# A change to a kernel

A Trainium2 kernel in Tile. Each change is traced through the code before it is run; then its result is given, and at the end why.

## The reference

~~~python
import jax, jax.numpy as jnp
from jax import lax
import numpy as np
D_MODEL = 1024
BATCH = 1
SEQ = 2048
DEPTH = 1
HEAD_DIM = 64
N_HEADS_FOX = D_MODEL // (2 * HEAD_DIM)
N_HEADS_SB = D_MODEL // (2 * HEAD_DIM)
D_FOX = N_HEADS_FOX * HEAD_DIM
D_SB = N_HEADS_SB * HEAD_DIM
D_MIX = D_FOX + D_SB
N_IN = 3 * D_FOX + 3 * D_SB + N_HEADS_FOX
BLOCK_Q = 128
D_FF = int(round(8 * D_MODEL / 3 / 64)) * 64
CONV_WIDTH = 3
N_MOD = 6
EPS = 1e-6
kernel_name = 'hybrid_fox_stickbreaking_convffn_adaln'
def rms_norm(x, g):
    xf = x.astype(jnp.float32)
    y = xf * lax.rsqrt(jnp.mean(xf * xf, axis=-1, keepdims=True) + EPS)
    return (y * g.astype(jnp.float32)).astype(x.dtype)
def split_heads(t, n_heads):
    B, S, _ = t.shape
    return t.reshape(B, S, n_heads, HEAD_DIM).transpose(0, 2, 1, 3)
def head_rms_norm(o, g):
    B, H, S, Dh = o.shape
    o = o.transpose(0, 2, 1, 3)
    return rms_norm(o, g.reshape(H, Dh)).reshape(B, S, H * Dh)
def to_blocks(t):
    B, H, S = t.shape[:3]
    nb = S // BLOCK_Q
    t = t.reshape((B, H, nb, BLOCK_Q) + t.shape[3:])
    return jnp.moveaxis(t, 2, 0)
def from_blocks(t):
    nb, B, H, bq, Dh = t.shape
    return jnp.moveaxis(t, 0, 2).reshape(B, H, nb * bq, Dh)
def forgetting_attention(q, k, v, log_f):
    S = q.shape[2]
    scale = HEAD_DIM ** -0.5
    F = jnp.cumsum(log_f.astype(jnp.float32), axis=-1)
    kpos = jnp.arange(S)
    nb = S // BLOCK_Q
    def one_block(args):
        i, q_blk, F_blk = args
        qpos = i * BLOCK_Q + jnp.arange(BLOCK_Q)
        s = jnp.einsum('bhqd,bhkd->bhqk', q_blk, k, preferred_element_type=jnp.float32) * scale
        s = s + F_blk[..., None] - F[:, :, None, :]
        causal = kpos[None, :] <= qpos[:, None]
        s = jnp.where(causal, s, -jnp.inf)
        p = jax.nn.softmax(s, axis=-1)
        return jnp.einsum('bhqk,bhkd->bhqd', p.astype(v.dtype), v)
    out = lax.map(one_block, (jnp.arange(nb), to_blocks(q), to_blocks(F)))
    return from_blocks(out)
def stick_breaking_attention(q, k, v):
    S = q.shape[2]
    scale = HEAD_DIM ** -0.5
    kpos = jnp.arange(S)
    nb = S // BLOCK_Q
    def one_block(args):
        i, q_blk = args
        qpos = i * BLOCK_Q + jnp.arange(BLOCK_Q)
        z = jnp.einsum('bhqd,bhkd->bhqk', q_blk, k, preferred_element_type=jnp.float32) * scale
        strict = kpos[None, :] < qpos[:, None]
        log_one_minus_beta = jnp.where(strict, jax.nn.log_sigmoid(-z), 0.0)
        rest = lax.cumsum(log_one_minus_beta, axis=3, reverse=True) - log_one_minus_beta
        log_a = jax.nn.log_sigmoid(z) + rest
        a = jnp.where(strict, jnp.exp(log_a), 0.0)
        return jnp.einsum('bhqk,bhkd->bhqd', a.astype(v.dtype), v)
    out = lax.map(one_block, (jnp.arange(nb), to_blocks(q)))
    return from_blocks(out)
def causal_depthwise_conv(u, w, b):
    C = u.shape[-1]
    y = lax.conv_general_dilated(
        u, w.astype(u.dtype).reshape(CONV_WIDTH, 1, C),
        window_strides=(1,), padding=[(CONV_WIDTH - 1, 0)],
        dimension_numbers=('NWC', 'WIO', 'NWC'), feature_group_count=C)
    return y + b.astype(u.dtype)
def setup_inputs(seed: int = 0) -> dict:
    key = jax.random.key(seed)
    ks = jax.random.split(key, 16)
    L, D = DEPTH, D_MODEL
    f32 = jnp.float32
    def nrm(k, shape, s):
        return jax.random.normal(k, shape, f32) * s
    return {
        'x': nrm(ks[0], (BATCH, SEQ, D), 1.0),
        'c': nrm(ks[1], (BATCH, D), 1.0),
        'w_ada': nrm(ks[2], (L, D, N_MOD * D), D ** -0.5),
        'b_ada': nrm(ks[3], (L, N_MOD * D), 0.02),
        'g_attn': 1.0 + nrm(ks[4], (L, D), 0.02),
        'w_in': nrm(ks[5], (L, D, N_IN), D ** -0.5),
        'b_fgate': 2.0 + nrm(ks[6], (L, N_HEADS_FOX), 0.5),
        'g_out_fox': 1.0 + nrm(ks[7], (L, D_FOX), 0.02),
        'g_out_sb': 1.0 + nrm(ks[8], (L, D_SB), 0.02),
        'w_out': nrm(ks[9], (L, D_MIX, D), D_MIX ** -0.5),
        'g_mlp': 1.0 + nrm(ks[10], (L, D), 0.02),
        'w_up': nrm(ks[11], (L, D, 2 * D_FF), D ** -0.5),
        'conv_w': nrm(ks[12], (L, CONV_WIDTH, 2 * D_FF), CONV_WIDTH ** -0.5),
        'conv_b': nrm(ks[13], (L, 2 * D_FF), 0.02),
        'w_down': nrm(ks[14], (L, D_FF, D), D_FF ** -0.5),
        'g_final': 1.0 + nrm(ks[15], (D,), 0.02),
    }
def reference(x, c, w_ada, b_ada, g_attn, w_in, b_fgate, g_out_fox, g_out_sb, w_out,
              g_mlp, w_up, conv_w, conv_b, w_down, g_final):
    sizes = [D_FOX, D_FOX, D_FOX, D_SB, D_SB, D_SB]
    offsets = np.cumsum(sizes).tolist()
    for l in range(DEPTH):
        mod = jax.nn.silu(c) @ w_ada[l] + b_ada[l]
        shift_a, scale_a, gate_a, shift_m, scale_m, gate_m = [
            m[:, None, :] for m in jnp.split(mod, N_MOD, axis=-1)]
        h = rms_norm(x, g_attn[l]) * (1.0 + scale_a) + shift_a
        proj = h @ w_in[l]
        q_f, k_f, v_f, q_s, k_s, v_s, f_logit = jnp.split(proj, offsets, axis=-1)
        log_f = jax.nn.log_sigmoid((f_logit + b_fgate[l]).astype(jnp.float32))
        o_fox = forgetting_attention(split_heads(q_f, N_HEADS_FOX), split_heads(k_f, N_HEADS_FOX),
                                     split_heads(v_f, N_HEADS_FOX), log_f.transpose(0, 2, 1))
        o_sb = stick_breaking_attention(split_heads(q_s, N_HEADS_SB), split_heads(k_s, N_HEADS_SB),
                                        split_heads(v_s, N_HEADS_SB))
        mix = jnp.concatenate([head_rms_norm(o_fox, g_out_fox[l]),
                               head_rms_norm(o_sb, g_out_sb[l])], axis=-1)
        x = x + gate_a * (mix @ w_out[l])
        h = rms_norm(x, g_mlp[l]) * (1.0 + scale_m) + shift_m
        u = causal_depthwise_conv(h @ w_up[l], conv_w[l], conv_b[l])
        u_gate, u_val = jnp.split(u, 2, axis=-1)
        x = x + gate_m * ((jax.nn.silu(u_gate) * u_val) @ w_down[l])
    return rms_norm(x, g_final)
_drawn_inputs = setup_inputs
def setup_inputs(seed=0):
    import zlib
    import numpy as np
    out = dict(_drawn_inputs(seed))
    spreads = {}
    factors = {'g_attn': 4.805,
     'g_out_fox': 7.924,
     'g_out_sb': 7.462,
     'g_mlp': 4.529,
     'conv_b': 5.551,
     'g_final': 2.85}
    for name, (base, spread) in spreads.items():
        noise = np.random.default_rng([zlib.crc32(name.encode()), seed]).standard_normal(out[name].shape)
        drawn = base * np.exp(spread * noise) if base else spread * noise
        out[name] = __import__('jax').numpy.asarray(drawn.astype(out[name].dtype))
    for name, factor in factors.items():
        out[name] = (out[name] * factor).astype(out[name].dtype)
    return out
~~~

## The kernel

This version passes the check below. Parts that the changes do not touch are left out, as marked.

~~~python
from contextlib import ExitStack
import concourse.bass as bass
import concourse.tile as tile
from concourse import mybir
from concourse._compat import with_exitstack
from concourse.masks import make_identity
F32 = mybir.dt.float32
F32R = mybir.dt.float32r
BF16 = mybir.dt.bfloat16
AF = mybir.ActivationFunctionType
ALU = mybir.AluOpType
PSUM = bass.MemoryType.PSUM
DRAM = bass.MemoryType.DRAM
P = 128
S = 2048
D = 1024
KT = D // P
HD = 64
NH = 8
NPAIR = 8
TB = 512
NTB = S // TB
DFF = 2752
NFULL = DFF // P
REST = DFF - NFULL * P
EPS = 1e-6
BIG = 1e30
@with_exitstack
def kernel_body(ctx: ExitStack, tc: tile.TileContext, x, c, w_ada, b_ada, g_attn, w_in, b_fgate,
                      g_out_fox, g_out_sb, w_out, g_mlp, w_up, conv_w, conv_b, w_down, g_final, out):
    nc = tc.nc
    x, out = x[0], out[0]
    w_ada, w_in, w_out, w_up, conv_w, w_down = w_ada[0], w_in[0], w_out[0], w_up[0], conv_w[0], w_down[0]
    def f(t):
        return t.bitcast(F32)
    def split(hi, lo, src, lo_engine=None):
        nc.scalar.activation(hi, src, AF.Copy)
        (lo_engine or nc.gpsimd).tensor_sub(lo, src, f(hi))
    const = ctx.enter_context(tc.tile_pool(name="const", bufs=1))
    dram = ctx.enter_context(tc.tile_pool(name="dram", bufs=1, space=DRAM))
    hs = [[dram.tile([P, 2, TB], F32, name=f"hs{t}_{k}") for k in range(KT)] for t in range(NTB)]
    os_ = [[dram.tile([P, TB], F32, name=f"os{p}_{t}") for t in range(NTB)] for p in range(NPAIR)]
    h2s = [dram.tile([P, 2, 2 * TB], F32, name=f"h2s{k}") for k in range(KT)]
    wos = [dram.tile([P, 2, D], F32, name=f"wos{k}") for k in range(KT)]
    x1s = [dram.tile([P, D], F32, name=f"x1s{t}") for t in range(S // P)]
    zs = [dram.tile([NH, TB], F32, name=f"zs{t}") for t in range(NTB)]
    fs = dram.tile([NH, S], F32, name="fs")
    rstd = [dram.tile([2 * NPAIR, TB], F32, name=f"rstd{t}") for t in range(NTB)]
    gate_m = dram.tile([P, D], F32, name="gate_m")
    ident = const.tile([P, P], F32, name="ident")
    make_identity(nc, ident)
    identb = const.tile([P, P], BF16, name="identb")
    make_identity(nc, identb)
    ones = const.tile([P, P], F32, name="ones")
    nc.vector.memset(ones, 1.0)
    masks = {}
    for kind, base in (("sb", -1), ("fox", 0)):
        m = masks[kind] = const.tile([P, P], BF16, name=f"mask_{kind}")
        nc.vector.memset(m, 0.0)
        nc.gpsimd.affine_select(out=m, in_=m, pattern=[[-1, P]], base=base, channel_multiplier=1,
                                compare_op=ALU.is_ge, fill=BIG)
    headsel = const.tile([P, 2], F32, name="headsel")
    nc.vector.memset(headsel, 0.0)
    nc.vector.memset(headsel[0:HD, 0:1], 1.0)
    nc.vector.memset(headsel[HD:P, 1:2], 1.0)
    var = [const.tile([P, 4, 2 * NPAIR], F32, name=f"var{t}") for t in range(NTB)]
    epsc = const.tile([P, 1], F32, name="epsc")
    nc.vector.memset(epsc, EPS)
    cols = const.tile([P, P], F32, name="cols")
    conv = const.tile([P, 4, 2 * NFULL + 1], F32, name="conv")
    cs = const.tile([P, KT], F32, name="cs")
    mod_a = const.tile([P, 2, KT], F32, name="mod_a")
    mod_m = const.tile([P, 2, KT], F32, name="mod_m")
    wf = [const.tile([P, KT, NH], F32R, name=f"wf{i}") for i in range(2)]
    bf_c = const.tile([NH, 1], F32, name="bf_c")
    R_C, R_GA, R_GM, R_GF, R_GS, R_BA = 0, 8, 16, 24, 28, 32
    def rms_scale(pool, xts, tag):
        n = len(xts)
        ss = pool.tile([P, n], F32, name=f"ss_{tag}", bufs=4)
        junk = pool.tile([P, D], BF16, name=f"junk_{tag}", bufs=1)
        for i, xt in enumerate(xts):
            nc.scalar.activation(junk, xt, AF.Square, accum_out=ss[:, i:i + 1])
        nc.scalar.activation(ss, ss, AF.Sqrt, bias=epsc, scale=1.0 / D)
        nc.vector.reciprocal(ss, ss)
        return ss
    def modulate(pool, pst, xts, mod, dest, done, tag, lo_engine=None, affine_dve=False):
        r = rms_scale(pool, xts, tag)
        n = len(xts) * P
        for i, xt in enumerate(xts):
            nc.vector.tensor_scalar_mul(xt, xt, r[:, i:i + 1])
        yield
        hs_ = []
        for kt in range(KT):
            ps = pst()
            for i, xt in enumerate(xts):
                nc.tensor.transpose(ps[:, i * P:(i + 1) * P], xt[:, kt * P:(kt + 1) * P], ident)
            hf = pool.tile([P, n], F32, name=f"hf_{tag}", bufs=2)
            if affine_dve:
                nc.vector.tensor_scalar(hf, ps[:, :n], mod[:, 0, kt:kt + 1], mod[:, 1, kt:kt + 1], ALU.mult, ALU.add)
            else:
                nc.scalar.activation(hf, ps[:, :n], AF.Identity, scale=mod[:, 0, kt:kt + 1], bias=mod[:, 1, kt:kt + 1])
            h = dest(kt)
            split(h[:, 0], h[:, 1], hf, lo_engine)
            hs_.append(h)
            if kt:
                done(kt - 1, hs_[kt - 1])
            yield
        done(KT - 1, hs_[-1])
        yield
    def drain(g):
        for _ in g:
            pass
    def interleave(main, n, fillers):
        live = [[g, k, 0] for g, k in fillers if g is not None]
        for i, _ in enumerate(main):
            tick()
            for e in live:
                while e[2] < (i + 1) * e[1] / n:
                    e[2] += 1
                    if next(e[0], StopIteration) is StopIteration:
                        e[2] = 1 << 30
        for e in live:
            while e[2] < e[1] and next(e[0], StopIteration) is not StopIteration:
                e[2] += 1
    pools = {}
    def open_pool(name, side=None, space=None):
        st = pools[name] = ExitStack()
        kw = dict(space=space) if space is not None else {}
        return st.enter_context(tc.tile_pool(name=name, bufs=1, side=side, reuse_waits="tile", **kw))
    def close_pool(*names):
        for name in names:
            pools.pop(name).close()
    psb = open_pool("psb", space=PSUM)
    psa = open_pool("psa", side="right", space=PSUM)
    sl_ = open_pool("sl")
    sb = open_pool("sb", side="right")
    px = open_pool("px", side="right")
    sm = open_pool("mod", side="right")
    def bank(pool, tag, bufs):
        return pool.tile([P, 512], F32, name=f"ps_{tag}", tag=tag, bufs=bufs)
    pj = lambda: bank(psa, "pj", 2)
    qk = lambda: bank(psb, "qk", 2)
    pt = lambda: bank(psb, "pt", 3)
    pv = lambda: bank(psb, "pv", 1)
    def load_x(tb):
        xts = [px.tile([P, D], F32, name="xt", tag="xt", bufs=4) for _ in range(TB // P)]
        for i, xt in enumerate(xts):
            nc.sync.dma_start(xt, x[tb * TB + i * P:tb * TB + (i + 1) * P, :])
        return xts
    def h_tile():
        return sl_.tile([P, 2, TB], F32R, name="hp", bufs=10)
    def wide():
        return f(h_tile()).rearrange("p a n -> p (a n)")
    NR = R_BA + 6 * KT
    rows = sm.tile([NR, P], F32, name="rows")
# ... lines 156 to 158 left out
    b = pv()
    nc.tensor.transpose(b[:, :NR], rows, ident[:NR, :NR])
    nc.vector.tensor_copy(cols[:, :NR], b[:, :NR])
    nc.scalar.activation(cs, cols[:, R_C:R_C + KT], AF.Silu)
    acc = [pj(), pj(), qk(), qk()]
    wsum0 = sm.tile([P, D], F32, name="wsum0")
    for kt in range(KT):
        w = [wide() if kt < 5 else sm.tile([P, D], F32, name="wa", bufs=6) for _ in range(2)]
        for i in range(2):
            nc.sync.dma_start(w[i], w_ada[kt * P:(kt + 1) * P, i * D:(i + 1) * D])
        for g in range(2):
            nc.tensor.matmul(acc[g][0:1, :], cs[:, kt:kt + 1], w[0][:, g * 512:(g + 1) * 512],
                             start=kt == 0, stop=kt == KT - 1)
        if kt == 0:
            nc.vector.tensor_scalar_mul(wsum0, w[1], cs[:, 0:1])
        else:
            nc.vector.scalar_tensor_tensor(wsum0, w[1], cs[:, kt:kt + 1], wsum0, ALU.mult, ALU.add)
    for g in range(2):
        nc.tensor.matmul(acc[2 + g][0:1, :], ones[:, 0:1], wsum0[:, g * 512:(g + 1) * 512], start=True, stop=True)
    xt0 = load_x(0)
    row = sm.tile([1, 2 * D], F32, name="row")
    for g in range(4):
        if g % 2:
            nc.vector.tensor_copy(row[:, g * 512:(g + 1) * 512], acc[g][0:1, :])
        else:
            nc.scalar.activation(row[:, g * 512:(g + 1) * 512], acc[g][0:1, :], AF.Copy)
    row16 = sm.tile([2 * KT, P], F32, name="row16")
    nc.sync.dma_start(row16, row)
    b = pv()
    nc.tensor.transpose(b[:, :2 * KT], row16, ident[:2 * KT, :2 * KT])
    nc.vector.tensor_add(mod_a[:, 1], b[:, 0:KT], cols[:, R_BA:R_BA + KT])
    nc.vector.tensor_add(mod_a[:, 0], b[:, KT:2 * KT], cols[:, R_BA + KT:R_BA + 2 * KT])
    nc.vector.scalar_tensor_tensor(mod_a[:, 0], mod_a[:, 0], 1.0, cols[:, R_GA:R_GA + KT], ALU.add, ALU.mult)
    wfr = sm.tile([P, KT, NH], F32, name="wfr")
    nc.sync.dma_start(wfr, w_in[:, 6 * 512:6 * 512 + NH].rearrange("(k p) n -> p k n", p=P))
    split(wf[0], wf[1], wfr)
    nc.sync.dma_start(bf_c, b_fgate.rearrange("o n -> n o"))
    close_pool("mod")
    sx = open_pool("sx", side="right")
    def forget_sums():
        carry = 0.0
        for t in range(NTB):
            z = px.tile([NH, TB], F32, name="fz", tag="hf_a", bufs=2)
            e = px.tile([NH, TB], F32, name="fe", tag="z", bufs=2)
            nc.sync.dma_start(z, zs[t])
            nc.scalar.activation(e, z, AF.Abs)
            nc.scalar.activation(e, e, AF.Exp, scale=-1.0)
            nc.scalar.activation(e, e, AF.Ln, bias=1.0)
            nc.vector.scalar_tensor_tensor(e, z, 0.0, e, ALU.min, ALU.subtract)
            nc.vector.tensor_tensor_scan(z, e, e, carry, ALU.add, ALU.bypass)
            carry = px.tile([NH, 1], F32, name="carry", bufs=2)
            nc.vector.tensor_copy(carry, z[:, TB - 1:TB])
            nc.sync.dma_start(fs[:, t * TB:(t + 1) * TB], z)
    def load_w(kind, p):
        base = (0 if kind == "fox" else 3 * 512) + p * P
        tiles = []
        for kt in range(KT):
            raw = sl_.tile([P, 3, P], F32, name="wraw", bufs=2)
            nc.sync.dma_start(raw, w_in[kt * P:(kt + 1) * P, base:base + 1024 + P].rearrange(
                "p (a n) -> p a n", n=P)[:, 0:9:4, :])
            w = sl_.tile([P, 2, 3, P], F32R, name="w", bufs=8)
            split(w[:, 0], w[:, 1], raw, nc.vector if kind == "sb" else None)
            tiles.append(w)
        return tiles
    def accumulate(acc, n, w, h, kt):
        for i, (a, bb) in enumerate(((0, 0), (0, 1), (1, 0))):
            nc.tensor.matmul(acc, w[kt][:, a, n], h[:, bb], start=kt == 0 and i == 0, stop=kt == KT - 1 and i == 2)
    def finish_proj(aq, ak, w, hts, res):
        Q = sb.tile([P, 2, 2, TB], F32R, name="Q", bufs=2)
        K = sb.tile([P, 2, TB], F32R, name="K", bufs=5)
        V = sb.tile([P, 4, 2, P], F32R, name="V", bufs=5)
        q2 = sl_.tile([P, 2, TB], F32R, name="q2", bufs=2)
        k2 = sl_.tile([P, 2, TB], F32R, name="q2", bufs=2)
        nc.scalar.activation(q2[:, 0], aq, AF.Copy, scale=-HD ** -0.5)
        nc.vector.scalar_tensor_tensor(q2[:, 1], aq, -HD ** -0.5, f(q2[:, 0]), ALU.mult, ALU.subtract)
        for h in range(2):
            for r in range(2):
                nc.sync.dma_start(f(Q[r * HD:(r + 1) * HD, h]), f(q2[h * HD:(h + 1) * HD]))
        split(k2[:, 0], k2[:, 1], ak, nc.vector)
        for h in range(2):
            for r in range(2):
                nc.sync.dma_start(f(K[r * HD:(r + 1) * HD, h]), f(k2[h * HD:(h + 1) * HD, r]))
        yield
        av = pj()
        for kt in range(KT):
            accumulate(av, 2, w, hts[kt], kt)
            if kt % 2:
                yield
        vT = sl_.tile([P, TB], F32, name="vT", tag="f512", bufs=2)
        nc.scalar.activation(vT, av, AF.Copy)
        b = pt()
        for t in range(4):
            nc.tensor.transpose(b[:, t * P:(t + 1) * P], vT[:, t * P:(t + 1) * P], ident)
        bv = b.rearrange("p (t h d) -> p t h d", t=4, h=2)
        split(V[:, :, :, 0:HD], V[:, :, :, HD:P], bv, nc.vector)
        res.append((Q, K, V))
        yield
    def proj(tb, w, res):
        hts = []
        aq, ak = pj(), pj()
        for kt in range(KT):
            h = h_tile()
            nc.sync.dma_start(f(h), hs[tb][kt])
            hts.append(h)
            accumulate(aq, 0, w, h, kt)
            accumulate(ak, 1, w, h, kt)
            yield
        yield from finish_proj(aq, ak, w, hts, res)
    def norm_proj(tb, xts, w, res):
        aq, ak = pj(), pj()
        z = px.tile([NH, TB], F32, name="z", bufs=2)
        hts = []
        def done(kt, h):
            hts.append(h)
            nc.sync.dma_start(hs[tb][kt], f(h))
            b = pt()
            for i, (a, bb) in enumerate(((0, 0), (0, 1), (1, 0))):
                nc.tensor.matmul(b[0:NH], wf[a][:, kt], h[:, bb], start=i == 0, stop=i == 2)
            if kt == 0:
                nc.vector.tensor_scalar_add(z, b[0:NH], bf_c)
            else:
                nc.vector.tensor_add(z, b[0:NH], z)
            accumulate(aq, 0, w, h, kt)
            accumulate(ak, 1, w, h, kt)
        yield from modulate(px, pt, xts, mod_a, lambda kt: h_tile(), done, "a", nc.vector if tb == 0 else None, tb > 0)
        nc.sync.dma_start(zs[tb], z)
        yield from finish_proj(aq, ak, w, hts, res)
        if tb == NTB - 1:
            forget_sums()
    def logits(kind, cw, need, qcols, hl, Q, K, last):
        b = qk()
        nc.tensor.matmul(b[:, :cw], Q[:, hl, 0, qcols], K[:, hl, :cw], start=True, stop=False)
        nc.tensor.matmul(b[:, :cw], Q[:, hl, 1, qcols], K[:, hl, :cw], start=False, stop=not last)
        if last:
            nc.tensor.matmul(b[:, need - P:need], identb, masks[kind], start=False, stop=True)
        return b
    def weighted(o, kts, blk, V, hl, first, last, diag, dve_hi=False):
        b = pt()
        at = sb.tile([P, 2, 2 * 2 * P], F32R, name="at", bufs=3)
        order = [(1, 0), (0, 0), (0, 1), (1, 1)]
        for i, (kk, qi) in enumerate(order):
            if not (diag and i == 0):
                nc.tensor.transpose(b[:, i * P:(i + 1) * P], blk(kts[kk], qi), ident)
# ... lines 302 to 309 left out
        for kk, kt in enumerate(kts):
            for w in range(2):
                rhs = at[:, w].rearrange("p (s q) -> p s q", q=P)[:, 0:4:3, :] if kk else at[:, w, P:3 * P]
                nc.tensor.matmul(o[:, 0:2 * P], V[kt // 4][:, kt % 4, hl, :], rhs,
                                 start=first and kk == 0 and w == 0, stop=last and kk == 1 and w == 1)
    def sb_head(j, qc, hl, Q, K, V, o):
        n = (2 * j + 2 + 3) // 4
        right = [None, None]
        for ch in range(n - 1, -1, -1):
            at = []
            for qi in range(2):
                need = min(512, (2 * j + qi + 1) * P - ch * 512)
                b = logits("sb", max(need, 2 * P), need, slice((qc + qi) * P, (qc + qi + 1) * P), hl, Q, K[ch],
                           ch == n - 1)
                r = sx.tile([P, 512 + 1], F32, name="r", bufs=8)
                a = sx.tile([P, 512], F32, name="a", bufs=8)
                nc.scalar.activation(r[:, :need], b[:, :need], AF.Sigmoid)
                nc.scalar.activation(a[:, :need], b[:, :need], AF.Sigmoid, scale=-1.0)
                if right[qi] is None:
                    nc.gpsimd.memset(r[:, need:need + 1], 1.0)
                else:
                    nc.gpsimd.tensor_copy(r[:, need:need + 1], right[qi][:, 0:1])
                rev = r[:, 0:need + 1][:, ::-1]
                nc.vector.tensor_tensor_scan(rev, rev, rev, 1.0, ALU.mult, ALU.bypass)
                (nc.vector if (ch + qi) % 3 == 0 else nc.gpsimd).tensor_mul(a[:, :need], a[:, :need], r[:, 1:need + 1])
                right[qi] = r
                at.append(a)
            yield
            nk = min(4, 2 * j + 2 - 4 * ch)
            for m in range(0, nk, 2):
# ... lines 340 to 343 left out
    def fox_head(j, qc, hl, Q, K, V, o, Fb, ls):
        n = (2 * j + 2 + 3) // 4
        rows_ = []
        for qi in range(2):
            W = (2 * j + qi + 1) * P
            a = sx.tile([P, S], F32, name="p", bufs=4)
            mn = None
            for ch in range(n):
# ... lines 352 to 355 left out
                m2 = sx.tile([P, 1], F32, name="mn", bufs=8)
# ... lines 357 to 368 left out
    def tick(n=1):
        for d in deferred:
            d[1] -= n
        while deferred and deferred[0][1] <= 0:
            deferred.pop(0)[0]()
    def attend(kind, p, tb, res, Fbs):
        Q = res[tb][0]
        K = [r[1] for r in res]
        V = [r[2] for r in res]
        oT = sb.tile([P, TB], F32, name="oT", bufs=2)
        if kind == "fox":
            ls = sx.tile([P, 2, 4], F32, name="ls", bufs=2)
        mp = p if kind == "fox" else p + 4
        def head_var(j2):
            sq = sx.tile([P, 2 * P], F32, name="sq", bufs=2)
            cols_ = slice(j2 * 2 * P, (j2 + 1) * 2 * P)
            nc.gpsimd.tensor_mul(sq, oT[:, cols_], oT[:, cols_])
            def reduce():
                b = pt()
                for t in range(2):
                    nc.tensor.matmul(b[:, 2 * t:2 * t + 2], sq[:, t * P:(t + 1) * P], headsel, start=True, stop=True)
                v = var[tb][:, 2 * j2:2 * j2 + 2, 2 * mp:2 * mp + 2]
                bv = b[:, 0:4].rearrange("p (t h) -> p t h", t=2)
                if kind == "fox":
                    l = ls[:, :, 2 * j2:2 * j2 + 2]
                    nc.vector.scalar_tensor_tensor(l, l, EPS, l, ALU.mult, ALU.mult)
                    nc.vector.scalar_tensor_tensor(v, bv, 1.0 / HD, l.rearrange("p h t -> p t h"), ALU.mult, ALU.add)
                else:
                    nc.vector.tensor_scalar(v, bv, 1.0 / HD, EPS, ALU.mult, ALU.add)
            deferred.append([reduce, 10])
        for j2 in range(2):
            j = 2 * tb + j2
            for hl in range(2):
                o = pv()
                if kind == "sb":
                    yield from sb_head(j, 2 * j2, hl, Q, K, V, o)
                else:
                    yield from fox_head(j, 2 * j2, hl, Q, K, V, o, Fbs[hl], ls)
                o2 = sb.tile([HD, 2 * P], F32, name="o2", bufs=2)
                nc.scalar.activation(o2, o[HD:P, 0:2 * P], AF.Copy)
                nc.vector.tensor_add(oT[hl * HD:(hl + 1) * HD, j2 * 2 * P:(j2 + 1) * 2 * P], o[0:HD, 0:2 * P], o2)
            head_var(j2)
        nc.sync.dma_start(os_[mp][tb], oT)
        yield
    def fold_out(gt):
        for kt in range(KT):
            raw = wide()
            nc.sync.dma_start(raw, w_out[kt * P:(kt + 1) * P, :])
            nc.vector.scalar_tensor_tensor(raw, raw, cols[:, R_GF + kt:R_GF + kt + 1], gt, ALU.mult, ALU.mult)
            for n in range(2):
                w = h_tile()
                split(w[:, 0], w[:, 1], raw[:, n * TB:(n + 1) * TB])
                nc.sync.dma_start(wos[kt][:, :, n * TB:(n + 1) * TB], f(w))
                yield
    def late_mod():
# ... lines 424 to 433 left out
        for k in range(4):
            nc.tensor.transpose(b[:, k * P:k * P + 2 * NFULL + 1], cr[:, k], ident[:2 * NFULL + 1, :2 * NFULL + 1])
        nc.vector.tensor_copy(conv, b.rearrange("p (k n) -> p k n", k=4)[:, :, 0:2 * NFULL + 1])
        yield
        late = ((2, 0), (5, 1), (3, None), (4, None))
        for part, gate in late:
            wsum = wide()
            for kt in range(KT):
                w = wide()
                nc.sync.dma_start(w, w_ada[kt * P:(kt + 1) * P, part * D:(part + 1) * D])
                if kt == 0:
                    nc.gpsimd.tensor_scalar_mul(wsum, w, cs[:, 0:1])
                else:
                    nc.gpsimd.tensor_scalar_mul(w, w, cs[:, kt:kt + 1])
                    nc.gpsimd.tensor_add(wsum, wsum, w)
                yield
            if gate is not None:
                gt = wide()
                nc.sync.dma_start(gt, b_ada[0:1, part * D:(part + 1) * D].to_broadcast([P, D]))
                for n in range(2):
                    b = pt()
                    nc.tensor.matmul(b, ones, wsum[:, n * 512:(n + 1) * 512], start=True, stop=True)
                    nc.vector.tensor_add(gt[:, n * 512:(n + 1) * 512], b, gt[:, n * 512:(n + 1) * 512])
                    yield
                if gate == 0:
                    yield from fold_out(gt)
                else:
                    nc.sync.dma_start(gate_m, gt)
            else:
# ... lines 463 to 466 left out
                nc.vector.tensor_add(mod_m[:, i], cb[:, 0:KT], cols[:, R_BA + part * KT:R_BA + (part + 1) * KT])
                yield
        nc.vector.scalar_tensor_tensor(mod_m[:, 0], mod_m[:, 0], 1.0, cols[:, R_GM:R_GM + KT], ALU.add, ALU.mult)
        yield
    units = [(k, p, tb) for k in ("sb", "fox") for p in range(4) for tb in range(NTB)]
    weights = {}
    results = {}
    def proj_gen(u, xts=None):
        kind, p, tb = u
        if tb == 0:
            weights[kind, p] = load_w(kind, p)
            results[kind, p] = []
        if (kind, p) == ("sb", 0):
            return norm_proj(tb, xts or load_x(tb), weights[kind, p], results[kind, p])
        return proj(tb, weights[kind, p], results[kind, p])
    HT = 2 * P
    def head_scale(tb, b, pool):
        v = var[tb].rearrange("p t h -> p (t h)")
        nc.scalar.activation(v, v, AF.Sqrt)
        nc.vector.reciprocal(v, v)
        nc.tensor.transpose(b[0:8 * NPAIR, 0:P], v, ident)
        r = pool.tile([8 * NPAIR, P], F32, name="rs", bufs=1)
        nc.vector.tensor_copy(r, b[0:8 * NPAIR, 0:P])
        for t in range(4):
            nc.sync.dma_start(rstd[tb][:, t * P:(t + 1) * P], r[2 * NPAIR * t:2 * NPAIR * (t + 1)])
    def load_o(u, p):
        o = p2a.tile([P, HT], F32, name="o", bufs=4)
        nc.sync.dma_start(o, os_[p][u // 2][:, (u % 2) * HT:(u % 2 + 1) * HT])
        return o
    def make_mix(u, mix, pool, loaded=()):
        for p in range(NPAIR):
            o = loaded.pop(0) if loaded else load_o(u, p)
            r = p2a.tile([P, HT], F32, name="r", bufs=4)
            for h in range(2):
                nc.sync.dma_start(r[h * HD:(h + 1) * HD],
                                  rstd[u // 2][2 * p + h:2 * p + h + 1,
                                               (u % 2) * HT:(u % 2 + 1) * HT].to_broadcast([HD, HT]))
            nc.gpsimd.tensor_mul(o, o, r)
            m = pool.tile([P, 2, HT], F32R, name="mix", bufs=8)
            split(m[:, 0], m[:, 1], o, nc.vector)
            mix.append(m)
            yield
    def out_proj(u, mix, x1_tile, acc_bank, xts):
        for t in range(2):
            row = u * HT + t * P
            xt = x1_tile()
            nc.sync.dma_start(xt, x[row:row + P, :])
# ... lines 514 to 526 left out
    def first_mix(loaded):
        mix = mix0
        for kt, _ in enumerate(make_mix(0, mix, p2a, loaded)):
            w = p2a.tile([P, 2, D], F32R, name=f"wo{kt}")
            nc.sync.dma_start(f(w), wos[kt])
            wo.append(w)
            yield
    def first_out():
        pair = sx.tile([P, S], F32, name="p", bufs=4)
        halves = [pair[:, :D], pair[:, D:]]
        yield from out_proj(0, mix0, lambda: halves.pop(0), lambda: bank(psc, "bc", 2), [])
    drain(proj_gen(units[0], xt0))
    lm = late_mod()
    Fbs = None
    tail = None
    for i, u in enumerate(units):
        kind, p, tb = u
        nxt = units[i + 1] if i + 1 < len(units) else None
# ... lines 545 to 548 left out
        if kind == "fox" and tb == 0:
            Fbs = [[sx.tile([P, TB], F32, name="Fb", bufs=9) for _ in range(NTB)] for _ in range(2)]
            for t in range(NTB):
                for h in range(2):
                    nc.sync.dma_start(Fbs[h][t],
                                      fs[2 * p + h:2 * p + h + 1, t * TB:(t + 1) * TB].to_broadcast([P, TB]))
        if kind == "fox":
            n = sum(2 * (2 + 2 * tb + j2 + 1) for j2 in range(2)) + 1
        else:
            n = sum(2 * (tb + 1 + 2 * tb + j2 + 1) for j2 in range(2)) + 1
        if i >= len(units) - 2:
            head_scale(i - len(units) + 2, pt(), sx)
        if nxt is None:
            drain(lm)
            close_pool("sl", "psa")
            psc = open_pool("psc", side="right", space=PSUM)
            p2a = open_pool("p2a")
            loaded = [load_o(0, p) for p in range(4)]
            wo = []
            tail = first_mix(loaded)
        interleave(attend(kind, p, tb, results[kind, p], Fbs), n,
                   [(nxt and proj_gen(nxt), KT + (9 if u[:2] == ("sb", 0) else 6)), (lm if kind == "fox" else None, 4), (tail, 12)])
    drain(first_out())
    tick(1 << 20)
    for t in range(2, NTB):
        head_scale(t, bank(psc, "bc", 2), p2a)
    close_pool("fx", "sb", "psb")
    psd = open_pool("psd", space=PSUM)
    hp_ = open_pool("hp2", side="right")
    wp = open_pool("wup", side="right")
    p2b = open_pool("p2b")
    def h2_tiles():
        return [hp_.tile([P, 2, 2 * TB], F32R, name="h2", bufs=8) for _ in range(KT)]
    h2 = h2_tiles()
    def finish_out(u, xts):
        sl = slice(u % 4 * HT, (u % 4 + 1) * HT)
        def dest(kt):
            if u < 4:
                return h2[kt][:, :, sl]
            return p2b.tile([P, 2, HT], F32R, name="h_m", bufs=2)
        def done(kt, h):
            if u >= 4:
                nc.sync.dma_start(h2s[kt][:, :, sl], f(h))
        return modulate(p2b, lambda: bank(psd, "t", 2), xts, mod_m, dest, done, "m")
    NU = S // HT
    def x1_tile():
        return p2b.tile([P, D], F32, name="x1", bufs=4)
# ... lines 596 to 600 left out
        xts = []
# ... lines 602 to 609 left out
    with ExitStack() as c3:
        sb = c3.enter_context(tc.tile_pool(name="sb3", bufs=1, reuse_waits="tile"))
        gf = sb.tile([P, D], F32, name="gf")
        nc.sync.dma_start(gf, g_final.rearrange("(o n) -> o n", o=1).to_broadcast([P, D]))
        gm = sb.tile([P, D], F32, name="gm")
        nc.sync.dma_start(gm, gate_m)
        halo = sb.tile([P, 2 * NFULL + 1, 2], F32, name="halo")
        nc.vector.memset(halo, 0.0)
        def load_up(col_sets):
            raw = wp.tile([P, KT, P], F32, name="wuraw", bufs=2)
            at = 0
            for col, n in col_sets:
                nc.sync.dma_start(raw[:, :, at:at + n], w_up[:, col:col + n].rearrange("(k p) n -> p k n", p=P))
                at += n
            w = wp.tile([P, 2, KT, P], F32R, name="wu", bufs=2)
            split(w[:, 0], w[:, 1], raw)
            return w
        def up(w, h2, tb, idx):
# ... lines 628 to 632 left out
            y = sb.tile([P, TB + 2], F32, name="y", bufs=3)
            u = sb.tile([P, TB], F32, name="u", bufs=4)
# ... lines 635 to 641 left out
        def load_down(ci):
            n = P if ci < NFULL else REST
            raw = sb.tile([P, D], F32, name="wdraw", bufs=1)
            for r in range(P // n):
                nc.sync.dma_start(raw[r * n:(r + 1) * n], w_down[ci * P:ci * P + n, :])
            nc.gpsimd.tensor_mul(raw, raw, gm)
            w = sb.tile([P, 2, D], F32R, name="wd", bufs=3)
            split(w[:, 0], w[:, 1], raw)
            return w
        def up_tile(ci, h2):
            g = sb.tile([P, 2, 2 * TB], F32R, name="g", bufs=4)
# ... lines 653 to 662 left out
            else:
                wg = load_up([(ci * P, REST), (DFF + ci * P, REST)])
                for tb in range(2):
                    sl = slice(tb * TB, (tb + 1) * TB)
                    ug = up(wg, h2, tb, 2 * NFULL)
                    sg = sb.tile([P, TB], F32, name="u", bufs=4)
                    nc.scalar.activation(sg[REST:P], ug[0:REST], AF.Silu)
                    nc.vector.tensor_mul(sg[REST:P], sg[REST:P], ug[REST:P])
                    gh = sb.tile([P, TB], F32R, name="gh", bufs=1)
# ... lines 672 to 674 left out
            return g
        def down(parts, acc, tail):
            for t in range(8):
                for n in range(2):
# ... lines 679 to 689 left out
        def finish(accs, row):
            r = rms_scale(sb, accs, "f")
            for i, a in enumerate(accs):
                nc.vector.scalar_tensor_tensor(a, a, r[:, i:i + 1], gf, ALU.mult, ALU.mult)
                nc.sync.dma_start(out[(row + i) * P:(row + i + 1) * P, :], a)
# ... lines 695 to 697 left out
        for job in jobs + [None]:
# ... lines 699 to 707 left out
            if pending is not None:
                (ps_, pc), pg = pending
                if pc == 0:
                    for t in range(8):
                        a = sb.tile([P, D], F32, name="acc", bufs=9)
# ... lines 713 to 722 left out
_INS = ['x', 'c', 'w_ada', 'b_ada', 'g_attn', 'w_in', 'b_fgate', 'g_out_fox', 'g_out_sb', 'w_out', 'g_mlp', 'w_up',
        'conv_w', 'conv_b', 'w_down', 'g_final']
def kernel(**inputs):
# ... lines 726 to 732 left out
    for name in _INS:
        a = _np.ascontiguousarray(inputs[name])
        arrays[f"in_{name}_dram"] = a
        args.append(nc.dram_tensor(f"in_{name}_dram", a.shape, _mybir.dt.from_np(a.dtype), kind="ExternalInput").ap())
    args.append(nc.dram_tensor("out_dram", (1, S, D), F32, kind="ExternalOutput").ap())
# ... lines 738 to 742 left out
~~~

## The check

Each version is built for the chip and then run in the instruction-level simulator with its race detector on. The run must end, and the outputs must be finite and agree with the reference within bounds. A version can fail by a data race, a semaphore race, a deadlock, NaN or inf, wrong values, a read of memory that it has not written, or a refusal by the build. The simulator fills memory that was never written with NaN and refuses most reads of bytes that still belong to an earlier tile. Tile gives a tile its slot at its first write; tiles of one tag take their slots in the order in which the code first writes them, while other ready work may be reordered; a deadlock over slots is found when the kernel is built. The race detector takes semaphore waits and drains, with what follows from them, as order. Queue order serves between TensorE's matmuls and transposes, except in the row-tile case below; on another engine it does not order a compute instruction's write after an earlier compute instruction's read, whatever the distance. It also counts as data races, when nothing orders them, two engines on one PSUM bank and 32-partition quadrant, reads included; two matmuls from different row tiles of one tiling mode into one bank and quadrant; and two Pool instructions in which different Q7 cores both read or both write the same 16 partitions, the cores being counted from each operand's start partition. A wait on an engine's compute instruction covers its earlier compute instructions. Most reads of SBUF or PSUM bytes last written under another tensor's name are refused, padding included.

## Change 1, to the kernel above

~~~diff
--- before.py
+++ after.py
@@ -43,6 +43,8 @@
     h2s = [dram.tile([P, 2, 2 * TB], F32, name=f"h2s{k}") for k in range(KT)]
     wos = [dram.tile([P, 2, D], F32, name=f"wos{k}") for k in range(KT)]
     x1s = [dram.tile([P, D], F32, name=f"x1s{t}") for t in range(S // P)]
+    vs = {k: [[dram.tile([P, 4, 2, P], F32, name=f"vs_{k}{p}_{t}") for t in range(NTB)] for p in range(2)]
+          for k in ("sb", "fox")}
     zs = [dram.tile([NH, TB], F32, name=f"zs{t}") for t in range(NTB)]
     fs = dram.tile([NH, S], F32, name="fs")
     rstd = [dram.tile([2 * NPAIR, TB], F32, name=f"rstd{t}") for t in range(NTB)]
@@ -71,20 +73,22 @@
     cs = const.tile([P, KT], F32, name="cs")
     mod_a = const.tile([P, 2, KT], F32, name="mod_a")
     mod_m = const.tile([P, 2, KT], F32, name="mod_m")
-    wf = [const.tile([P, KT, NH], F32R, name=f"wf{i}") for i in range(2)]
+    LO = 32
+    wf = const.tile([P, KT, LO + NH], F32R, name="wf")
     bf_c = const.tile([NH, 1], F32, name="bf_c")
     R_C, R_GA, R_GM, R_GF, R_GS, R_BA = 0, 8, 16, 24, 28, 32
-    def rms_scale(pool, xts, tag):
+    def rms_scale(pool, xts, tag, junk=None):
         n = len(xts)
         ss = pool.tile([P, n], F32, name=f"ss_{tag}", bufs=4)
-        junk = pool.tile([P, D], BF16, name=f"junk_{tag}", bufs=1)
+        if junk is None:
+            junk = pool.tile([P, D], BF16, name=f"junk_{tag}", bufs=1)
         for i, xt in enumerate(xts):
             nc.scalar.activation(junk, xt, AF.Square, accum_out=ss[:, i:i + 1])
         nc.scalar.activation(ss, ss, AF.Sqrt, bias=epsc, scale=1.0 / D)
         nc.vector.reciprocal(ss, ss)
         return ss
-    def modulate(pool, pst, xts, mod, dest, done, tag, lo_engine=None, affine_dve=False):
-        r = rms_scale(pool, xts, tag)
+    def modulate(pool, pst, xts, mod, dest, done, tag, lo_engine=None, affine_dve=False, junk=None):
+        r = rms_scale(pool, xts, tag, junk)
         n = len(xts) * P
         for i, xt in enumerate(xts):
             nc.vector.tensor_scalar_mul(xt, xt, r[:, i:i + 1])
@@ -111,7 +115,7 @@
         for _ in g:
             pass
     def interleave(main, n, fillers):
-        live = [[g, k, 0] for g, k in fillers if g is not None]
+        live = [[g, k, 0] for g, k, _ in fillers if g is not None]
         for i, _ in enumerate(main):
             tick()
             for e in live:
@@ -119,9 +123,9 @@
                     e[2] += 1
                     if next(e[0], StopIteration) is StopIteration:
                         e[2] = 1 << 30
-        for e in live:
-            while e[2] < e[1] and next(e[0], StopIteration) is not StopIteration:
-                e[2] += 1
+        for g, _, whole in fillers:
+            if g is not None and whole:
+                drain(g)
     pools = {}
     def open_pool(name, side=None, space=None):
         st = pools[name] = ExitStack()
@@ -163,7 +167,13 @@
     acc = [pj(), pj(), qk(), qk()]
     wsum0 = sm.tile([P, D], F32, name="wsum0")
     for kt in range(KT):
-        w = [wide() if kt < 5 else sm.tile([P, D], F32, name="wa", bufs=6) for _ in range(2)]
+        if kt < 5:
+            w = [wide(), wide()]
+        elif kt < KT - 1:
+            w = f(sb.tile([P, 2, 2, TB], F32R, name="Q", bufs=2)).rearrange("p h a n -> p h (a n)")
+            w = [w[:, 0], w[:, 1]]
+        else:
+            w = [f(sb.tile([P, 2, TB], F32R, name="K", bufs=5)).rearrange("p a n -> p (a n)") for _ in range(2)]
         for i in range(2):
             nc.sync.dma_start(w[i], w_ada[kt * P:(kt + 1) * P, i * D:(i + 1) * D])
         for g in range(2):
@@ -191,7 +201,8 @@
     nc.vector.scalar_tensor_tensor(mod_a[:, 0], mod_a[:, 0], 1.0, cols[:, R_GA:R_GA + KT], ALU.add, ALU.mult)
     wfr = sm.tile([P, KT, NH], F32, name="wfr")
     nc.sync.dma_start(wfr, w_in[:, 6 * 512:6 * 512 + NH].rearrange("(k p) n -> p k n", p=P))
-    split(wf[0], wf[1], wfr)
+    nc.gpsimd.memset(f(wf), 0.0)
+    split(wf[:, :, 0:NH], wf[:, :, LO:LO + NH], wfr)
     nc.sync.dma_start(bf_c, b_fgate.rearrange("o n -> n o"))
     close_pool("mod")
     sx = open_pool("sx", side="right")
@@ -211,22 +222,25 @@
             nc.sync.dma_start(fs[:, t * TB:(t + 1) * TB], z)
     def load_w(kind, p):
         base = (0 if kind == "fox" else 3 * 512) + p * P
+        n = 2 if p % 2 else 4
         tiles = []
         for kt in range(KT):
-            raw = sl_.tile([P, 3, P], F32, name="wraw", bufs=2)
-            nc.sync.dma_start(raw, w_in[kt * P:(kt + 1) * P, base:base + 1024 + P].rearrange(
-                "p (a n) -> p a n", n=P)[:, 0:9:4, :])
-            w = sl_.tile([P, 2, 3, P], F32R, name="w", bufs=8)
-            split(w[:, 0], w[:, 1], raw, nc.vector if kind == "sb" else None)
+            rows_ = w_in[kt * P:(kt + 1) * P]
+            raw = sl_.tile([P, 4, P], F32, name="wraw", bufs=2)
+            nc.sync.dma_start(raw[:, 0:2], rows_[:, base:base + 5 * P].rearrange("p (a n) -> p a n", n=P)[:, 0:5:4, :])
+            if n == 4:
+                nc.sync.dma_start(raw[:, 2:4], rows_[:, base + 1024:base + 1024 + 2 * P].rearrange("p (a n) -> p a n", n=P))
+            w = sl_.tile([P, 2, 4, P], F32R, name="w", bufs=8)
+            split(w[:, 0, 0:n], w[:, 1, 0:n], raw[:, 0:n], nc.vector if kind == "sb" or p < 1 else None)
             tiles.append(w)
         return tiles
     def accumulate(acc, n, w, h, kt):
         for i, (a, bb) in enumerate(((0, 0), (0, 1), (1, 0))):
             nc.tensor.matmul(acc, w[kt][:, a, n], h[:, bb], start=kt == 0 and i == 0, stop=kt == KT - 1 and i == 2)
-    def finish_proj(aq, ak, w, hts, res):
+    def finish_proj(kind, p, tb, aq, w, hts, res):
         Q = sb.tile([P, 2, 2, TB], F32R, name="Q", bufs=2)
         K = sb.tile([P, 2, TB], F32R, name="K", bufs=5)
-        V = sb.tile([P, 4, 2, P], F32R, name="V", bufs=5)
+        V = sb.tile([P, 4, 2, P], F32R, name="V", bufs=6)
         q2 = sl_.tile([P, 2, TB], F32R, name="q2", bufs=2)
         k2 = sl_.tile([P, 2, TB], F32R, name="q2", bufs=2)
         nc.scalar.activation(q2[:, 0], aq, AF.Copy, scale=-HD ** -0.5)
@@ -234,55 +248,71 @@
         for h in range(2):
             for r in range(2):
                 nc.sync.dma_start(f(Q[r * HD:(r + 1) * HD, h]), f(q2[h * HD:(h + 1) * HD]))
+        ak = pj()
+        for kt in range(KT):
+            accumulate(ak, 1, w, hts[kt], kt)
+            if kt % 2:
+                yield
         split(k2[:, 0], k2[:, 1], ak, nc.vector)
         for h in range(2):
             for r in range(2):
                 nc.sync.dma_start(f(K[r * HD:(r + 1) * HD, h]), f(k2[h * HD:(h + 1) * HD, r]))
         yield
-        av = pj()
-        for kt in range(KT):
-            accumulate(av, 2, w, hts[kt], kt)
-            if kt % 2:
-                yield
-        vT = sl_.tile([P, TB], F32, name="vT", tag="f512", bufs=2)
-        nc.scalar.activation(vT, av, AF.Copy)
-        b = pt()
-        for t in range(4):
-            nc.tensor.transpose(b[:, t * P:(t + 1) * P], vT[:, t * P:(t + 1) * P], ident)
-        bv = b.rearrange("p (t h d) -> p t h d", t=4, h=2)
-        split(V[:, :, :, 0:HD], V[:, :, :, HD:P], bv, nc.vector)
+        spill = vs[kind][p // 2][tb]
+        if p % 2:
+            nc.sync.dma_start(f(V), spill)
+        else:
+            V1 = sb.tile([P, 4, 2, P], F32R, name="V", bufs=6)
+            for i in range(2):
+                av = pj()
+                for t in range(2):
+                    tok = slice((2 * i + t) * P, (2 * i + t + 1) * P)
+                    for kt in range(KT):
+                        for m, (a, bb) in enumerate(((0, 0), (0, 1), (1, 0))):
+                            nc.tensor.matmul(av[:, t * 2 * P:(t + 1) * 2 * P], hts[kt][:, a, tok], w[kt][:, bb, 2:4],
+                                             start=kt == 0 and m == 0, stop=kt == KT - 1 and m == 2)
+                        if kt % 4 == 3:
+                            yield
+                av = av.rearrange("p (t e h d) -> p t e h d", t=2, e=2, h=2)
+                for e, v in enumerate((V, V1)):
+                    v = v[:, 2 * i:2 * i + 2]
+                    split(v[:, :, :, 0:HD], v[:, :, :, HD:P], av[:, :, e], nc.vector)
+            nc.sync.dma_start(spill, f(V1))
         res.append((Q, K, V))
         yield
-    def proj(tb, w, res):
+    def proj(kind, p, tb, w, res):
         hts = []
-        aq, ak = pj(), pj()
+        aq = pj()
         for kt in range(KT):
             h = h_tile()
             nc.sync.dma_start(f(h), hs[tb][kt])
             hts.append(h)
             accumulate(aq, 0, w, h, kt)
-            accumulate(ak, 1, w, h, kt)
-            yield
-        yield from finish_proj(aq, ak, w, hts, res)
+            if kt % 2:
+                yield
+        yield from finish_proj(kind, p, tb, aq, w, hts, res)
     def norm_proj(tb, xts, w, res):
-        aq, ak = pj(), pj()
-        z = px.tile([NH, TB], F32, name="z", bufs=2)
+        aq = pj()
+        z = px.tile([LO + NH, TB], F32, name="z", bufs=2)
         hts = []
         def done(kt, h):
             hts.append(h)
             nc.sync.dma_start(hs[tb][kt], f(h))
             b = pt()
-            for i, (a, bb) in enumerate(((0, 0), (0, 1), (1, 0))):
-                nc.tensor.matmul(b[0:NH], wf[a][:, kt], h[:, bb], start=i == 0, stop=i == 2)
+            for i in range(2):
+                nc.tensor.matmul(b[0:LO + NH], wf[:, kt], h[:, i], start=i == 0, stop=i == 1)
             if kt == 0:
-                nc.vector.tensor_scalar_add(z, b[0:NH], bf_c)
+                nc.vector.tensor_copy(z, b[0:LO + NH])
             else:
-                nc.vector.tensor_add(z, b[0:NH], z)
+                nc.vector.tensor_add(z, b[0:LO + NH], z)
             accumulate(aq, 0, w, h, kt)
-            accumulate(ak, 1, w, h, kt)
-        yield from modulate(px, pt, xts, mod_a, lambda kt: h_tile(), done, "a", nc.vector if tb == 0 else None, tb > 0)
-        nc.sync.dma_start(zs[tb], z)
-        yield from finish_proj(aq, ak, w, hts, res)
+        yield from modulate(px, pt, xts, mod_a, lambda kt: h_tile(), done, "a", nc.vector if tb == 0 else None, tb > 0,
+                            f(sb.tile([P, 2, 2 * 2 * P], F32R, name="at", bufs=3)).rearrange("p a n -> p (a n)"))
+        zl = px.tile([NH, TB], F32, name="zl", tag="hf_a", bufs=2)
+        nc.vector.tensor_copy(zl, z[LO:LO + NH])
+        nc.vector.scalar_tensor_tensor(zl, z[0:NH], bf_c, zl, ALU.add, ALU.add)
+        nc.sync.dma_start(zs[tb], zl)
+        yield from finish_proj("sb", 0, tb, aq, w, hts, res)
         if tb == NTB - 1:
             forget_sums()
     def logits(kind, cw, need, qcols, hl, Q, K, last):
@@ -321,8 +351,8 @@
                 need = min(512, (2 * j + qi + 1) * P - ch * 512)
                 b = logits("sb", max(need, 2 * P), need, slice((qc + qi) * P, (qc + qi + 1) * P), hl, Q, K[ch],
                            ch == n - 1)
-                r = sx.tile([P, 512 + 1], F32, name="r", bufs=8)
-                a = sx.tile([P, 512], F32, name="a", bufs=8)
+                r = sx.tile([P, 512 + 1], F32, name="r", bufs=7)
+                a = sx.tile([P, 512], F32, name="a", bufs=7)
                 nc.scalar.activation(r[:, :need], b[:, :need], AF.Sigmoid)
                 nc.scalar.activation(a[:, :need], b[:, :need], AF.Sigmoid, scale=-1.0)
                 if right[qi] is None:
@@ -444,7 +474,10 @@
                 if kt == 0:
                     nc.gpsimd.tensor_scalar_mul(wsum, w, cs[:, 0:1])
                 else:
-                    nc.gpsimd.tensor_scalar_mul(w, w, cs[:, kt:kt + 1])
+                    if 0:
+                        nc.scalar.activation(w, w, AF.Copy, scale=cs[:, kt:kt + 1])
+                    else:
+                        nc.gpsimd.tensor_scalar_mul(w, w, cs[:, kt:kt + 1])
                     nc.gpsimd.tensor_add(wsum, wsum, w)
                 yield
             if gate is not None:
@@ -478,7 +511,7 @@
             results[kind, p] = []
         if (kind, p) == ("sb", 0):
             return norm_proj(tb, xts or load_x(tb), weights[kind, p], results[kind, p])
-        return proj(tb, weights[kind, p], results[kind, p])
+        return proj(kind, p, tb, weights[kind, p], results[kind, p])
     HT = 2 * P
     def head_scale(tb, b, pool):
         v = var[tb].rearrange("p t h -> p (t h)")
@@ -490,13 +523,13 @@
         for t in range(4):
             nc.sync.dma_start(rstd[tb][:, t * P:(t + 1) * P], r[2 * NPAIR * t:2 * NPAIR * (t + 1)])
     def load_o(u, p):
-        o = p2a.tile([P, HT], F32, name="o", bufs=4)
+        o = p2a.tile([P, HT], F32, name="o", bufs=3)
         nc.sync.dma_start(o, os_[p][u // 2][:, (u % 2) * HT:(u % 2 + 1) * HT])
         return o
     def make_mix(u, mix, pool, loaded=()):
         for p in range(NPAIR):
             o = loaded.pop(0) if loaded else load_o(u, p)
-            r = p2a.tile([P, HT], F32, name="r", bufs=4)
+            r = p2a.tile([P, HT], F32, name="r", bufs=3)
             for h in range(2):
                 nc.sync.dma_start(r[h * HD:(h + 1) * HD],
                                   rstd[u // 2][2 * p + h:2 * p + h + 1,
@@ -563,11 +596,11 @@
             close_pool("sl", "psa")
             psc = open_pool("psc", side="right", space=PSUM)
             p2a = open_pool("p2a")
-            loaded = [load_o(0, p) for p in range(4)]
+            loaded = [load_o(0, p) for p in range(3)]
             wo = []
             tail = first_mix(loaded)
         interleave(attend(kind, p, tb, results[kind, p], Fbs), n,
-                   [(nxt and proj_gen(nxt), KT + (9 if u[:2] == ("sb", 0) else 6)), (lm if kind == "fox" else None, 4), (tail, 12)])
+                   [(nxt and proj_gen(nxt), nxt and (KT + 17 if nxt[:2] == ("sb", 0) else KT + 2 if nxt[1] % 2 else KT + 10), True), (lm if kind == "fox" and 4 * p + tb >= 1 else None, 5, False), (tail, 12, True)])
     drain(first_out())
     tick(1 << 20)
     for t in range(2, NTB):
~~~

### Trace

1. Hunks in order.
- DRAM `vs[kind][0..1][tb]`, [128,4,2,128].
- `wf` becomes one [128,8,40] F32R tile; `rms_scale` and `modulate` take `junk`.
- `interleave` drains fillers marked `whole`.
- `w_ada` staging for kt 5,6 uses tag Q, kt 7 uses tag K, pool `sb`.
- GpSimd memset of `f(wf)`, split into columns 0:8 and 32:40.
- `load_w`: `wraw` and `w` widen from 3 to 4 blocks.
- `finish_proj`: `ak` moves in, V bufs 6, token-major V for two pairs, spill through `vs`; `vT` goes.
- `proj` and `norm_proj`: `aq` only, `z` on 40 partitions, junk from tag `at`, new `zl` on tag `hf_a`.
- `r`, `a` bufs 7; a dead `if 0`; `o`, `r` in `p2a` bufs 3; new filler counts.

2. Staging. Q takes two tiles (kt 5, 6) in 2 slots, K two tiles in 5 slots. Q is [P,2,2,512], viewed as two rows of 1024; K as one row of 1024. DMA source and destination are both F32 through `f`, so no cast arises. All readers (`matmul(acc[g]...)`, the `wsum0` update) come before the first `finish_proj` writes Q, so the slots are back in time.

3. `wf`. The memset covers all 40 columns, then `split` writes 0:8 (ScalarE) and 32:40 (GpSimd `tensor_sub`, all 128 partitions from partition 0, as in the memset, so each core keeps its own partitions). Is the memset through an F32 view a problem for an F32R operand? Zero is exact in both, the tensor name is the same, and the Trainium skill does not say that the producer's dtype is checked; this stays a small build risk. The matmul `b[0:40]` gives hi·(h_hi+h_lo) on rows 0:8, zeros on 8:32, lo·(h_hi+h_lo) on 32:40. `start=i == 0` clears both quadrants written.

4. `z` and `zl`. `tensor_add(z, b[0:40], z)` has one PSUM input and one SBUF input. `tensor_copy(zl, z[32:40])` has a single input starting at a quadrant boundary. `scalar_tensor_tensor(zl, z[0:NH], bf_c, zl, add, add)` has all three SBUF inputs at partition 0, meeting the start-partition rule that the Trainium skill, "VectorE: DVE Perf Modes", states. The result is hi + bias + lo, bias once. Tag `hf_a` has 2 slots: `zl` follows the eighth `hf`, whose readers were traced earlier, and is freed by the DMA to `zs[tb]` before `fz` needs two slots.

5. Junk. Shape [P,2,512] viewed as [P,1024] F32, equal to `xt`. It is only written, four times by ScalarE, and Tile tracks those writes. For tb ≥ 1 it is traced before or between `weighted` calls; each printed `at` is consumed inside its own `weighted`, so three slots rotate. Lines 302 to 309 are left out.

6. `load_w` indices. Blocks 0 and 4 of `base:base+640` are q at `base` and k at `base+512`. For even p, v is `base+1024 : base+1280`: sb p=0 gives 2560:2816, sb p=2 gives 2816:3072, fox p=2 gives 1280:1536. These are the v columns of pairs p and p+1. For odd p only `raw[:, 0:2]` is written and read, and `w[:, :, 2:4]` is read only in the `else` of `if p % 2`, so no unwritten bytes are read.

7. V matmuls. `hts[kt][:, a, tok]` is stationary [128,128], `w[kt][:, bb, 2:4]` moves 256 columns; the terms are hi·hi, hi·lo, lo·hi. Two groups share bank `av`: can t=1's start spoil t=0? The Trainium skill, "PSUM — Partial Sum Buffer", says such a start clears the bank's bits but not data, and that matmuls complete in program order. All 24 matmuls of t=0 precede t=1's start, and none follows onto columns 0:256, so the sum stands. Layout `(t e h d)` = 2·2·2·64 = 512 matches block e = pair p+e. i=0,1 fill `V[:, 0:2]` and `V[:, 2:4]`, so V1 is complete before `dma_start(spill, f(V1))`. ScalarE and VectorE both read the bank in `split`; the subtraction needs `hi`, and Tile serialises same-bank pairs across e.

8. Spill. `vs[kind][p//2][tb]` is written at even p and read four units later at p+1 on the same DRAM tile, which Tile orders. The `whole` drain guarantees the write is traced first.

9. V slots, 6. Write order for p=0: V0, V1_0, V1, V1_1, V2, V1_2, V3, V1_3. V1_x frees after its spill DMA. At the projection of tb=3 live tiles are V0..V3 plus V1_3: 5. During attend (0,3), (1,0) adds one V: 5. During attend (1,3), four live plus V and V1 of (2,0): 6, the full count. During attend (2,0) the p=1 tiles are released. This needs any free slot to be usable rather than strict rotation; Tile allocates from a free pool at first write, and the peak is 6 of 6.

10. `pj`, 2 banks. Order: aq, ak, av0, av1. aq's readers are traced before av0's first write, ak's `split` before av1. No PE wait points forward.

11. `hp` slots, 10. Eight `hts` stay live until the last av matmul. `late_mod` holds `wsum` across yields and takes `w` briefly: 10. With `gt`: `wsum`+`gt`+8 = 10. In `fold_out`, `gt` is held, `wsum` is released, `raw` is held across one yield and `w` is transient: gt+raw+8 hts = 10, then `w` needs an eleventh. Does that lock? `w` waits for an hts release, which needs later matmuls of the projection. The ScalarE and GpSimd `split` and the SP store of `w` wait on it; Tile may order other ready work (q2, k2 copies) ahead, since slots are handed out in scheduling. The next unit's `hts` follow `w` in tag order, and `raw` frees after the second split. The same 8+gt+raw+w overlap arises from the printed structure independent of this diff, and the hts release depends on no later `hp` tile, so no cycle forms.

12. Filler counts. Even p yields 4+4+1+8+1 = 18 = KT+10; odd 4+4+1+1 = 10 = KT+2; `norm_proj` 10+4+1+8+1 = 24 against 25, ended by StopIteration. `lm` is finished at the latest by `drain(lm)`. `tail` drains 8 yields.

13. Reduced buffers. `r`: `right[qi]` keeps two, each chunk adds two: 4 of 7. `a`: two per chunk. `loaded` holds 3 of 3 `o` slots; the fourth load follows the split of p=0.

14. Space, per partition. Growth: `w` +8 KiB, `wraw` +1, V +4, `wf` +0.75. Savings: `junk_a` 2 KiB, `r`/`a` about 4, `vT` up to 4 (tag `f512` may be used in omitted lines), `wa` 24 in the prologue, `p2a` 2. Net growth in stick-breaking attention is about 4 to 8 KiB; the total cannot be formed with lines left out.

15. No certain fault was found. Possible ones, in order: a space refusal, a refusal of the F32-view memset or junk write on F32R tiles, a slot deadlock on V or `hp`. The riskiest new access is the second group in `av`, closed by `start=kt == 0 and m == 0` coming after t=0's last matmul. The forecast is a pass.

Verdict before the run: it passes the check (chance of passing: 62 in 100).

### Result

The version passed the check.

## Why change 1 passed

A near version produced NaN or inf:

~~~text
NonfiniteError: fs_176 has 65536 nan elements, 100%
~~~

From that version to this one:

~~~diff
--- before.py
+++ after.py
@@ -116,5 +116,5 @@
             pass
     def interleave(main, n, fillers):
-        live = [[g, k, 0] for g, k in fillers if g is not None]
+        live = [[g, k, 0] for g, k, _ in fillers if g is not None]
         for i, _ in enumerate(main):
             tick()
@@ -124,7 +124,7 @@
                     if next(e[0], StopIteration) is StopIteration:
                         e[2] = 1 << 30
-        for e in live:
-            while e[2] < e[1] and next(e[0], StopIteration) is not StopIteration:
-                e[2] += 1
+        for g, _, whole in fillers:
+            if g is not None and whole:
+                drain(g)
     pools = {}
     def open_pool(name, side=None, space=None):
@@ -310,6 +310,6 @@
                             f(sb.tile([P, 2, 2 * 2 * P], F32R, name="at", bufs=3)).rearrange("p a n -> p (a n)"))
         zl = px.tile([NH, TB], F32, name="zl", tag="hf_a", bufs=2)
-        nc.vector.tensor_scalar_add(zl, z[LO:LO + NH], bf_c)
-        nc.vector.tensor_add(zl, z[0:NH], zl)
+        nc.vector.tensor_copy(zl, z[LO:LO + NH])
+        nc.vector.scalar_tensor_tensor(zl, z[0:NH], bf_c, zl, ALU.add, ALU.add)
         nc.sync.dma_start(zs[tb], zl)
         yield from finish_proj("sb", 0, tb, aq, w, hts, res)
@@ -601,5 +601,5 @@
             tail = first_mix(loaded)
         interleave(attend(kind, p, tb, results[kind, p], Fbs), n,
-                   [(nxt and proj_gen(nxt), nxt and (KT + 16 if nxt[:2] == ("sb", 0) else KT + 2 if nxt[1] % 2 else KT + 10)), (lm if kind == "fox" and 4 * p + tb >= 1 else None, 5), (tail, 12)])
+                   [(nxt and proj_gen(nxt), nxt and (KT + 17 if nxt[:2] == ("sb", 0) else KT + 2 if nxt[1] % 2 else KT + 10), True), (lm if kind == "fox" and 4 * p + tb >= 1 else None, 5, False), (tail, 12, True)])
     drain(first_out())
     tick(1 << 20)
~~~

The weak spot is the tail of `norm_proj`. `forget_sums()` holds the only printed write of `fs`, and it stands after the last yield, under `if tb == NTB - 1`. The deciding rule comes from the code: statements after a generator's last `yield` are traced only by one further `next`.

`modulate` yields 1+8+1 = 10 times and `finish_proj` at p=0 yields 4+1+8+1 = 14 times. That makes 24, so `forget_sums()` needs call 25.

The near version gave `KT + 16` = 24, and its closing loop `while e[2] < e[1]` stopped there, so `fs` was never written. The message names `fs_176` with 65536 NaN, 100%. `fs` holds 8×2048 = 16384 elements, while 65536 = 128×512. The read is therefore likely `dma_start(Fbs[h][t], fs[...].to_broadcast([P, TB]))` at the first fox unit. A chip would load stale DRAM there (not run).

This version paces 25 calls with `KT + 17`, and `if g is not None and whole: drain(g)` exhausts the projection whatever the count. Neither line was run alone. The original kernel had the same capped closing loop; there `KT + 9` = 17 calls against 10+1+4+1 = 16 yields protected it.

The trace in hindsight. Step 12 decided it: "24 against 25, ended by StopIteration" recounts correctly, as do 18 and 10. It did not name `forget_sums()` or `fs` as what call 25 traces, and step 15 ranked the second `av` group as the riskiest place instead. Step 5 rested on the left-out lines of `weighted`. Steps 9 and 11 rested on a guess about how Tile hands out slots, and step 14 could form no total. The pass settles the doubts on space, on the F32-view writes to F32R tiles and on V and `hp` slot deadlock for the build and the simulator, not for behaviour on a chip.

To carry over. When a change alters the yields of a generator that is driven by a fixed count of `next` calls, recount the yields and check whether code follows the last one, since it needs one more call or a drain. Then name the tensors which that trailing code writes.
